# A change to a kernel

A Trainium2 kernel in Tile. Each change is traced through the code before it is run; then its result is given, and at the end why.

## The inputs

From the reference program:

~~~python
D_MODEL = 1024
BATCH = 1
SEQ = 1024
DEPTH = 1
GRID_W = 64
EPS = 1e-6
D_MIX = D_MODEL
NA_HEAD_DIM = 64
NA_WIDTH = D_MIX // 2
NA_HEADS = NA_WIDTH // NA_HEAD_DIM
NA_KH = 8
NA_KW = 16
DN_HEAD_DIM = 128
DN_WIDTH = D_MIX - NA_WIDTH
DN_HEADS = DN_WIDTH // DN_HEAD_DIM
DN_CONV = 5
DN_CHUNK = 64
IN_SIZES = (NA_WIDTH,) * 4 + (DN_WIDTH,) * 4 + (DN_HEADS,) * 4
D_IN = sum(IN_SIZES)
CHUNK = 64
Q_BLOCK = 128
SB_HEADS = 8
SB_HEAD_DIM = D_MODEL // SB_HEADS
SB_WIDTH = SB_HEADS * SB_HEAD_DIM
RET_HEADS = 4
RET_KEY_DIM = D_MODEL // RET_HEADS
RET_VAL_DIM = D_MODEL // RET_HEADS
RET_QK_WIDTH = RET_HEADS * RET_KEY_DIM
RET_WIDTH = RET_HEADS * RET_VAL_DIM
ROPE_BASE = 10000.0
SPLIT_SIZES = (SB_WIDTH, SB_WIDTH, SB_WIDTH, SB_WIDTH,
               RET_QK_WIDTH, RET_QK_WIDTH, RET_WIDTH, RET_WIDTH,
               D_MODEL, D_MODEL)
IN_COLS = sum(SPLIT_SIZES)
SPLIT_POINTS = tuple(int(v) for v in np.cumsum(SPLIT_SIZES)[:-1])
_drawn_inputs = setup_inputs
def setup_inputs(seed=0):
    out = dict(first_inputs(seed))
    for name, value in second_inputs(seed + 1).items():
        if name != "x":
            out[name + "_2"] = value
    return out
def setup_inputs(seed=0):
    import zlib
    import numpy as np
    out = dict(_drawn_inputs(seed))
    spreads = {}
    factors = {'norm_w': 3.753,
     'qk_gain_q': 8.0,
     'qk_gain_k': 8.0,
     'rpb': 41.444,
     'dn_norm_w': 16.819,
     'b_merge_2': 64.0,
     'sb_q_gain_2': 64.0,
     'sb_k_gain_2': 64.0,
     'ret_out_gain_2': 33.24,
     'norm_gain_2': 4.203}
    for name, (base, spread) in spreads.items():
        noise = np.random.default_rng([zlib.crc32(name.encode()), seed]).standard_normal(out[name].shape)
        drawn = base * np.exp(spread * noise) if base else spread * noise
        out[name] = __import__('jax').numpy.asarray(drawn.astype(out[name].dtype))
    for name, factor in factors.items():
        out[name] = (out[name] * factor).astype(out[name].dtype)
    return out
~~~

## The kernel

This version passes the check below. Parts that the changes do not touch are left out, as marked.

~~~python
import math
from contextlib import ExitStack
import numpy as np
import concourse.bass as bass
import concourse.tile as tile
from concourse import mybir
from concourse.masks import make_identity
from concourse._compat import with_exitstack
F32 = mybir.dt.float32
F32R = mybir.dt.float32r
AF = mybir.ActivationFunctionType
ALU = mybir.AluOpType
AX = mybir.AxisListType
PSUM = bass.MemoryType.PSUM
DRAM = bass.MemoryType.DRAM
P = 128
T = 1024
NM = 8
NK = 8
EPS = 1e-6
NEG = -1.0e30
def f32(ap):
    return ap.bitcast(F32)
def na_rs(r):
    return min(max(r - 4, 0), 8)
@with_exitstack
def tile_kernel(ctx: ExitStack, tc: tile.TileContext, I: dict, out: bass.AP, dbg=None, stop=None):
    nc = tc.nc
    dbg = dbg or {}
    def dump(name, ap):
        if name in dbg:
            nc.sync.dma_start(out=dbg[name], in_=ap)
    const = ctx.enter_context(tc.tile_pool(name="const", bufs=1))
    wraw = ctx.enter_context(tc.tile_pool(name="wraw", bufs=3))
    wpool = ctx.enter_context(tc.tile_pool(name="wpool", bufs=10))
    psA = ctx.enter_context(tc.tile_pool(name="psA", bufs=3, space=PSUM))
    psB = ctx.enter_context(tc.tile_pool(name="psB", bufs=1, space=PSUM))
    dram = ctx.enter_context(tc.tile_pool(name="dram", bufs=1, space=DRAM))
    ident = const.tile([P, P], F32, name="ident")
    make_identity(nc, ident)
    def load_const(name, shape, src=None, tl=None):
        t = const.tile(shape, F32, name=tl or ("c_" + name))
        nc.sync.dma_start(out=t, in_=I[name] if src is None else src)
        return t
    def split_unit(src, ncol, pool=None, tag="wu", parts=1):
        raw = (wraw if ncol <= 512 else pool).tile([P, ncol], F32, tag="raw", name="raw", bufs=3)
        dst = raw if parts == 1 else raw.rearrange("p (g c) -> p g c", g=parts)
        nc.sync.dma_start(out=dst, in_=src)
        u = (pool or wpool).tile([P, 2, ncol], F32R, tag=tag, name="wu")
        nc.gpsimd.tensor_scalar(out=u[:, 0, :], in0=raw, scalar1=1.0, scalar2=0.0, op0=ALU.mult, op1=ALU.add)
        nc.gpsimd.tensor_tensor(out=u[:, 1, :], in0=raw, in1=f32(u[:, 0, :]), op=ALU.subtract)
        return u
    def load_units(w, c0, width, parts=1, stride=0, pool=None, tag="wu"):
        us = []
        for k in range(NK):
            rows = w[k * P:(k + 1) * P, :]
            if parts == 1:
                src = rows[:, c0:c0 + width]
            else:
                src = rows[:, c0:c0 + parts * stride].rearrange("p (g s) -> p g s", g=parts)[:, :, :width]
            us.append(split_unit(src, width * parts, pool, tag, parts))
        return us
    PASSES = ((0, 0), (0, 1), (1, 0))
    def bank(tag, w=512):
        if tag == "a":
            return psA.tile([P, w], F32, tag="a", name="acc")
        return psB.tile([P, w], F32, tag=tag, name="p" + tag, bufs=2 if tag == "z" else 1)
    def dense_tok(hT, us, c0, n, order=None):
        order = order or list(range(NM))
        for ms in (order[0:2], order[2:3], order[3:4], order[4:5], order[5:6], order[6:8]):
            accs = [bank("a") for _ in ms]
            for k in range(NK):
                for acc, m in zip(accs, ms):
                    for i, (a, b) in enumerate(PASSES):
                        nc.tensor.matmul(acc[:, :n], lhsT=hT[a][:, k, m * P:(m + 1) * P], rhs=us[k][:, b, c0:c0 + n],
                                         start=(k == 0 and i == 0), stop=(k == NK - 1 and i == 2))
            for a, m in zip(accs, ms):
                yield m, a
    def dense_col(hT, us, c0):
        accs = [bank("a") for _ in range(2)]
        for k in range(NK):
            for i, (a, b) in enumerate(((0, 0), (1, 0), (0, 1))):
                for half in range(2):
                    nc.tensor.matmul(accs[half], lhsT=us[k][:, b, c0:c0 + P], rhs=hT[a][:, k, half * 512:(half + 1) * 512],
                                     start=(k == 0 and i == 0), stop=(k == NK - 1 and i == 2))
        return accs
    def rsqrt_small(dst, src, mul, eps, eshape):
        nc.gpsimd.tensor_scalar(out=dst, in0=src, scalar1=mul, scalar2=eps, op0=ALU.mult, op1=ALU.add)
        nc.gpsimd.tensor_tensor(out=dst, in0=dst, in1=mhalf[:, :eshape], op=ALU.pow)
    class Halves:
        def __init__(self, a, b):
            self.ab = (a, b)
        def __getitem__(self, key):
            p, k, t = key
            if isinstance(k, slice):
                assert k.start // 4 == (k.stop - 1) // 4
                return self.ab[k.start // 4][p, k.start % 4:(k.stop - 1) % 4 + 1, t]
            return self.ab[k // 4][p, k % 4, t]
    def new_halves(name, k):
        return [hpp.tile([P, 4, T], F32R, name=name + x + str(k), tag=x + str(k)) for x in ("hi", "lo")]
    def join(a, b):
        return (Halves(a[0], b[0]), Halves(a[1], b[1]))
    def new_hT(hpool, name):
        hi = hpool.tile([P, NK, T], F32R, name=name + "h", tag="hhi")
        lo = hpool.tile([P, NK, T], F32R, name=name + "l", tag="hlo")
        return (hi, lo)
    tcycle = [0]
    def tbank(tags):
        tcycle[0] += 1
        return bank(tags[tcycle[0] % len(tags)])
    def norm_transpose(hT, xs, m0, gain, tags):
        w = len(xs) * P
        sl = slice(m0 * P, m0 * P + w)
        for k in range(NK):
            pt = tbank(tags)
            for j, x in enumerate(xs):
                nc.tensor.transpose(pt[:, j * P:(j + 1) * P], x[:, k * P:(k + 1) * P], ident)
            nc.scalar.activation(out=hT[0][:, k, sl], in_=pt[:, :w], func=AF.Copy, scale=gain[:, k:k + 1])
            nc.vector.scalar_tensor_tensor(out=hT[1][:, k, sl], in0=pt[:, :w], scalar=gain[:, k:k + 1],
                                           in1=f32(hT[0][:, k, sl]), op0=ALU.mult, op1=ALU.subtract)
    def drain(g):
        for _ in g:
            pass
    def take(g, n):
        for _ in range(n):
            if next(g, None) is None:
                return
    mhalf = const.tile([P, 64], F32, name="mhalf")
    nc.vector.memset(mhalf, -0.5)
    ones2 = const.tile([P, 2], F32, name="ones2")
    nc.vector.memset(ones2, 1.0)
    d_pk = dram.tile([2, NM, P, 4, 4, P], F32, name="d_pk")
    d_v = dram.tile([NM, P, 4, P], F32, name="d_v")
    d_sz = dram.tile([P, NM, 512], F32, name="d_sz")
    d_N = dram.tile([64, P, P], F32, name="d_N")
    d_X = dram.tile([P, 64, 64], F32, name="d_X")
    d_XF = dram.tile([2, NM, P, 4, P], F32, name="d_XF")
    d_g = dram.tile([8, T], F32, name="d_g")
    d_att = dram.tile([P, NM, 512], F32, name="d_att")
    d_x1 = dram.tile([NM, P, T], F32, name="d_x1")
    sm = ctx.enter_context(tc.tile_pool(name="sm", bufs=1))
    hp = tc.tile_pool(name="hp", bufs=1, side="right")
    hpp = hp.__enter__()
    hT = join(new_halves("h1", 0), new_halves("h1", 1))
    norm_w = const.tile([P, NK], F32, name="c_norm_w")
    with tc.tile_pool(name="xp", bufs=8) as xp:
        xts = []
        for m in range(NM):
            xt = xp.tile([P, T], F32, tag="x", name="xt")
# ... lines 150 to 154 left out
        for m in range(NM):
            xt = xts[m]
            xs = xp.tile([P, T], F32, tag="xs", name="xs")
            ss = xp.tile([P, 1], F32, tag="ss", name="ss")
# ... lines 159 to 172 left out
    gates = sm.tile([P, NM, 16], F32, name="gates")
    def emit_dz(acc, m, x):
        zt = na1.tile([P, 256], F32, tag="sq", name="zt", bufs=2)
        nc.scalar.activation(out=zt, in_=acc[:, 0:256], func=AF.Silu)
        nc.gpsimd.tensor_tensor(out=zt.rearrange("p (h d) -> p h d", h=2), in0=zt.rearrange("p (h d) -> p h d", h=2),
                                in1=dnw.unsqueeze(1).to_broadcast([P, 2, P]), op=ALU.mult)
        nc.sync.dma_start(out=d_sz[:, m, x * 256:(x + 1) * 256], in_=zt)
    naA = tc.tile_pool(name="naA", bufs=1, side="right")
    na1 = naA.__enter__()
    us = load_units(I["w_in"], 3840, 272)
    for m, acc in dense_tok(hT, us, 0, 272):
        nc.vector.tensor_copy(out=gates[:, m, :], in_=acc[:, 256:272])
        emit_dz(acc, m, 1)
    gp_ = tc.tile_pool(name="gp", bufs=1)
    gp = gp_.__enter__()
    onesPP = gp.tile([P, P], F32, name="onesPP")
    nc.vector.memset(onesPP, 1.0)
    trile = gp.tile([P, P], F32, name="trile")
    trige = gp.tile([P, P], F32, name="trige")
# ... lines 192 to 194 left out
    beta = sm.tile([P, 8, NM], F32, name="beta")
    graw = gp.tile([P, 8, NM], F32, name="graw")
    t1 = gp.tile([P, 8, NM], F32, name="gt1")
# ... lines 198 to 209 left out
    gc = sm.tile([P, 8, NM], F32, name="gc")
# ... lines 211 to 216 left out
    growt = gp.tile([64, P], F32, name="growt")
    nc.vector.tensor_copy(out=growt, in_=pgt[:64, 0:P])
    nc.sync.dma_start(out=d_g.rearrange("a (n c) -> (a n) c", n=NM), in_=growt)
    el = sm.tile([P, 8, NM], F32, name="el")
    eS = sm.tile([P, 8, NM], F32, name="eS")
    rq = sm.tile([P, 4, NM], F32, name="rq")
    gp_.__exit__(None, None, None)
    with tc.tile_pool(name="dn", bufs=1) as dn:
        for h in range(4):
            kt = dn.tile([P, NM, P], F32, tag="kt", name="kt")
            vt = dn.tile([P, NM, P], F32, tag="sct", name="vt", bufs=2)
            kT = dn.tile([P, T], F32, tag="kT", name="kT")
            us = load_units(I["w_in"], 2048 + 128 * h, 128, parts=3, stride=512)
            sT = []
            for b in range(3):
                pad = dn.tile([P, T + 4], F32, tag="pad", name="pad", bufs=2)
# ... lines 233 to 236 left out
                cv = dn.tile([P, T], F32, tag="cv", name="cv", bufs=2)
# ... lines 238 to 242 left out
                s = dn.tile([P, T], F32, tag="s%d" % b, name="s", bufs=2 if b < 1 else 1)
                nc.scalar.activation(out=s, in_=cv, func=AF.Silu)
                sT.append(s)
            sq = dn.tile([P, T], F32, tag="cv", name="sq", bufs=2)
# ... lines 247 to 253 left out
            ks = dn.tile([P, NM], F32, tag="ks", name="ks", bufs=2)
            junk = dn.tile([P, P], F32, tag="junk", name="junk")
# ... lines 256 to 277 left out
            for d in range(2):
                dh = d * 4 + h
                G = dn.tile([P, NM, P], F32, tag="G", name="G", bufs=2)
# ... lines 281 to 290 left out
                def decay(a, b, sgn, strict, tag):
                    E = dn.tile([P, NM, P], F32, tag=tag, name="E")
                    nc.vector.tensor_tensor(out=E, in0=a, in1=b, op=ALU.subtract)
                    nc.gpsimd.affine_select(out=E, in_=E, pattern=[[0, NM], [sgn, P]],
                                            compare_op=ALU.is_gt if strict else ALU.is_ge, fill=NEG,
                                            base=0, channel_multiplier=-sgn)
                    nc.scalar.activation(out=E, in_=E, func=AF.Exp)
                    return E
# ... lines 299 to 301 left out
                else:
                    E2 = decay(gb, G, 1, True, "E1")
                    nc.vector.tensor_tensor(out=E2, in0=E2, in1=bb, op=ALU.mult)
                    for g in range(2):
# ... lines 306 to 310 left out
                        for dd_, E in enumerate((E0, E2)):
                            N = dn.tile([P, 4, P], F32, tag="IN", name="N", bufs=2)
# ... lines 313 to 317 left out
                    for g in range(2):
# ... lines 319 to 323 left out
                        for dd_, E in enumerate((E0, E1)):
                            IT = dn.tile([P, 4, P], F32, tag="IN", name="IT", bufs=2)
# ... lines 326 to 328 left out
            for d in range(2):
                dh, G = d * 4 + h, Gs[d]
                nc.scalar.activation(out=G, in_=G, func=AF.Exp)
                for f, src in enumerate((kT, sT[0])):
                    sc_t = dn.tile([P, NM, P], F32, tag="sct", name="sct", bufs=2)
# ... lines 334 to 336 left out
                sc_t = dn.tile([P, NM, P], F32, tag="sct", name="sct", bufs=2)
                nc.vector.tensor_tensor(out=sc_t, in0=kt, in1=el[:, dh, :].unsqueeze(2).to_broadcast([P, NM, P]), op=ALU.mult)
                nc.sync.dma_start(out=d_pk[d, :, :, 2, h, :].rearrange("n p c -> p n c"), in_=sc_t)
        us = load_units(I["w_in"], 3584, 256)
        for m, acc in dense_tok(hT, us, 0, 256):
# ... lines 342 to 348 left out
    naB = tc.tile_pool(name="naB", bufs=1, side="right")
    na = naB.__enter__()
    sv = tc.tile_pool(name="sv", bufs=1)
    svp = sv.__enter__()
    def solver():
        X = svp.tile([P, 64, 64], F32, name="X")
        nv = d_N.rearrange("a (b r) (e c) -> a b r e c", b=2, e=2)
        for b in range(2):
            nc.sync.dma_start(out=X[b * 64:(b + 1) * 64], in_=nv[:, b, :, b, :])
        tmp = svp.tile([P, 512], F32, name="svt")
        yield 1
        for j in range(62, 0, -1):
            w = 63 - j
            h = (j + 1) // 2 if j * w > 512 else j
            for r0, r1 in ((0, h), (h, j)):
                if r0 == r1:
                    continue
                n = r1 - r0
                tv = tmp[:, :n * w].rearrange("p (r c) -> p r c", r=n)
                nc.vector.tensor_tensor(out=tv, in0=X[:, r0:r1, j:j + 1].to_broadcast([P, n, w]),
                                        in1=X[:, j:j + 1, j + 1:64].to_broadcast([P, n, w]), op=ALU.mult)
                nc.vector.tensor_tensor(out=X[:, r0:r1, j + 1:64], in0=X[:, r0:r1, j + 1:64], in1=tv, op=ALU.add)
            yield 1
        nc.vector.memset(X.rearrange("p r c -> p (r c)")[:, 0:64 * 64:65], 1.0)
        nc.sync.dma_start(out=d_X.rearrange("p r c -> p (r c)"), in_=X.rearrange("p r c -> p (r c)"))
        yield 1
    namask = na.tile([P, 64], F32, name="namask")
    nc.sync.dma_start(out=namask, in_=I["na_mask"])
    last_na = [None]
    def na_proj(p, hold):
        us = load_units(I["w_in"], 128 * p, 128, parts=4, stride=512)
        qn = na.tile([P, NM, P], F32, tag="qn", name="qn", bufs=2)
        kS = [na.tile([P, T], F32R, tag="kS%d" % hh, name="kS", bufs=2) for hh in range(2)]
        v = na1.tile([P, NM, P], F32, tag="v", name="v", bufs=2)
        z = na1.tile([P, NM, P], F32, tag="z", name="z", bufs=2)
        TB = []
        for hh in range(2):
            tb = na.tile([P, 22, 64], F32, tag="tb", name="tb", bufs=2)
            nc.sync.dma_start(out=tb, in_=I["rpb"][2 * p + hh])
            nc.gpsimd.tensor_tensor(out=tb, in0=tb, in1=namask.unsqueeze(1).to_broadcast([P, 22, 64]), op=ALU.add)
            TB.append(tb)
        hold.append((qn, kS, v, z, TB))
        kns = []
        for m, acc in dense_tok(hT, us, 0, 512):
            j = m % 4
            sq = na1.tile([P, 256], F32, tag="sq", name="sq", bufs=2)
            nc.scalar.activation(out=sq, in_=acc[:, 0:256], func=AF.Square)
            ss = na1.tile([P, 4], F32, tag="ss", name="ss", bufs=2)
            nc.vector.tensor_reduce(out=ss, in_=sq.rearrange("p (h d) -> p h d", h=4), op=ALU.add, axis=AX.X)
            rsqrt_small(ss, ss, 1.0 / 64, EPS, 4)
            nc.scalar.copy(out=v[:, m, :], in_=acc[:, 256:384])
            nc.scalar.copy(out=z[:, m, :], in_=acc[:, 384:512])
            nc.vector.tensor_tensor(out=qn[:, m, :].rearrange("p (h d) -> p h d", h=2),
                                    in0=acc[:, 0:128].rearrange("p (h d) -> p h d", h=2),
                                    in1=ss[:, 0:2].unsqueeze(2).to_broadcast([P, 2, 64]), op=ALU.mult)
            kn = na1.tile([P, 2, 2, 64], F32, tag="kn", name="kn", bufs=4)
# ... lines 405 to 419 left out
        last_na[0] = nc.scalar.activation(out=z, in_=z, func=AF.Silu)
        yield 1
    def na_attn(p, tiles):
        qn, kS, v, z, TB = tiles[p]
        def scores(t, hh, st):
            rl, ru = na_rs(2 * t), na_rs(2 * t + 1)
            b0 = 14 if 2 <= t <= 5 else rl - 2 * t + 6
            if hh == 0:
                qd = na.tile([P, 2, 2, 64], F32, tag="qd", name="qd", bufs=2)
                nc.vector.tensor_copy(out=qd, in_=qn[:, t, :].rearrange("p (h d) -> p h d", h=2).unsqueeze(2).to_broadcast([P, 2, 2, 64]))
                po = bank("op"[t % 2])
                for x in range(2):
                    nc.tensor.transpose(po[:, 256 + x * P:256 + (x + 1) * P], qd[:, x].rearrange("p x d -> p (x d)"), ident)
                qS = na.tile([P, 2, 256], F32R, tag="qS", name="qS", bufs=2)
                nc.scalar.activation(out=qS[:, 0, :], in_=po[:, 256:512], func=AF.Copy, scale=gq)
                nc.vector.scalar_tensor_tensor(out=qS[:, 1, :], in0=po[:, 256:512], scalar=gq, in1=f32(qS[:, 0, :]),
                                               op0=ALU.mult, op1=ALU.subtract)
                q2 = None
                if rl != ru:
                    q2 = na.tile([P, 2, 64], F32, tag="q2", name="q2", bufs=2)
                    nc.scalar.activation(out=q2, in_=po[:, 256:512].rearrange("p (h c) -> p h c", h=2)[:, :, 64:128],
                                         func=AF.Copy, scale=gq)
                rs2 = na.tile([P, 2], F32, tag="rs2", name="rs2", bufs=3)
                st = (po, qS, q2, rs2, rl, ru)
            po, qS, q2, rs2, rl, ru = st
            ps = bank("z")
            for x in range(2):
                nc.tensor.matmul(ps, lhsT=qS[:, x, hh * P:(hh + 1) * P], rhs=kS[hh][:, rl * 64:rl * 64 + 512],
                                 start=(x == 0), stop=(x == 1))
            if rl != ru:
                nc.tensor.matmul(ps[64:128, 0:64], lhsT=q2[:, hh, :], rhs=f32(kS[hh][:, (rl + 8) * 64:(rl + 9) * 64]),
                                 start=True, stop=True)
            s = na.tile([P, 512], F32, tag="s", name="s", bufs=3)
            mx = na.tile([P, 1], F32, tag="mx", name="mx", bufs=4)
            nc.vector.tensor_tensor_reduce(out=s, in0=ps, in1=TB[hh][:, b0:b0 + 8, :].rearrange("p j c -> p (j c)"),
                                           scale=1.0, scalar=-3.0e38, op0=ALU.add, op1=ALU.max, accum_out=mx)
            nc.vector.tensor_scalar_mul(out=mx, in0=mx, scalar1=-1.0)
            nc.scalar.activation(out=s, in_=s, func=AF.Exp, bias=mx, accum_out=rs2[:, hh:hh + 1])
            return st, s
        def values(t, hh, st, s):
            po, qS, q2, rs2, rl, ru = st
            hs = slice(hh * 64, hh * 64 + 64)
            pt = bank("t")
            for i in range(4):
                nc.tensor.transpose(pt[:, i * P:(i + 1) * P], s[:, i * P:(i + 1) * P], ident)
            PT = na.tile([P, 512], F32, tag="PT", name="PT", bufs=2)
            nc.scalar.copy(out=PT, in_=pt)
            v0 = rl // 2
            if rl == ru:
                for i in range(4):
                    nc.tensor.matmul(po[:, hs], lhsT=PT[:, i * P:(i + 1) * P], rhs=v[:, v0 + i, hs],
                                     start=(i == 0), stop=(i == 3))
            else:
                for i in range(1, 4):
                    nc.tensor.matmul(po[:, hs], lhsT=PT[:, i * P:(i + 1) * P], rhs=v[:, v0 + i, hs],
                                     start=(i == 1), stop=False)
                nc.tensor.matmul(po[:, hs], lhsT=PT[64:128, 0:P], rhs=v[64:128, v0, hs], start=False, stop=False)
                nc.tensor.matmul(po[0:64, hs], lhsT=PT[0:64, 0:64], rhs=v[0:64, v0, hs], start=False, stop=True)
                nc.tensor.matmul(po[64:128, hs], lhsT=PT[0:64, 64:P], rhs=v[0:64, v0 + 4, hs], start=False, stop=True)
            if hh == 1:
                nc.vector.reciprocal(out=rs2, in_=rs2)
                for x in range(2):
                    xs_ = slice(x * 64, x * 64 + 64)
                    nc.vector.scalar_tensor_tensor(out=z[:, t, xs_], in0=po[:, xs_], scalar=rs2[:, x:x + 1],
                                                   in1=z[:, t, xs_], op0=ALU.mult, op1=ALU.mult)
        st, prev = None, None
        for t in range(NM):
            for hh in range(2):
                st, s = scores(t, hh, st)
                if prev:
                    values(*prev)
                prev = (t, hh, st, s)
            yield 1
        values(*prev)
        nc.sync.dma_start(out=d_att[:, :, p * P:(p + 1) * P], in_=z)
    sol = solver()
    take(sol, 2)
    cur = []
# ... lines 498 to 508 left out
    sc_ = tc.tile_pool(name="sc", bufs=1)
    sc = sc_.__enter__()
    def merges():
        for dh in range(8):
            d = dh // 4
            tt = sc.tile([P, NM, P], F32, tag="tt", name="tt", bufs=2)
# ... lines 515 to 519 left out
            n12 = sc.tile([64, NM, 64], F32, tag="n12", name="n12")
# ... lines 521 to 524 left out
            x1t = sc.tile([64, 512], F32, tag="x1t", name="x1t")
# ... lines 526 to 530 left out
            wt = sc.tile([P, 512], F32, tag="wt", name="wt")
# ... lines 532 to 537 left out
            if d == 1:
                xf = sc.tile([P, NM, P], F32, tag="xf", name="xf")
# ... lines 540 to 549 left out
    def scan(sc):
        S = [None, None]
        tags = scan_tags
        oacc = hpp.tile([P, NM, 4, P], F32, name="oacc", tag="lo0")
        hv = lambda ap: ap.rearrange("p (h c) -> p h c", h=4)
        def load(i, d):
            n = i if d == 0 else NM - 1 - i
            a = wpool.tile([P, 8, P], F32, tag="wu", name="wsa")
            nc.sync.dma_start(out=a, in_=d_pk[d, n, :, 0:2].rearrange("p f h c -> p (f h) c"))
            c = wpool.tile([P, 8, P], F32, tag="wu", name="wsc")
            nc.sync.dma_start(out=c[:, 0:4, :], in_=d_v[n])
            nc.sync.dma_start(out=c[:, 4:8, :], in_=d_XF[d, n])
            b = wpool.tile([P, 8, P], F32, tag="wu", name="wsb")
            nc.sync.dma_start(out=b, in_=d_pk[d, n, :, 2:4].rearrange("p f h c -> p (f h) c"))
            return n, a, b, c
        def first(i, d, w):
            n, a, b, c = w
            r = c[:, 0:4, :]
            if i > 0:
                p1 = bank(tags[0])
                for h in range(4):
                    nc.tensor.matmul(p1[:, h * P:(h + 1) * P], lhsT=a[:, h, :], rhs=S[d][:, h, :], start=True, stop=True)
                nc.vector.tensor_tensor(out=r, in0=r, in1=hv(p1), op=ALU.subtract)
        def second(i, d, w):
            n, a, b, c = w
            p2 = bank("a")
            for h in range(4):
                nc.tensor.matmul(p2[:, h * P:(h + 1) * P], lhsT=c[:, 4 + h, :], rhs=c[:, h, :], start=True, stop=True)
            nc.scalar.copy(out=c[:, 0:4, :], in_=hv(p2))
        def third(i, d, w):
            n, a, b, c = w
            vn = c[:, 0:4, :]
            So = S[d]
            p5 = bank(tags[2])
            if i > 0:
                for h in range(4):
                    nc.tensor.matmul(p5[:, h * P:(h + 1) * P], lhsT=a[:, 4 + h, :], rhs=So[:, h, :], start=(h == 0), stop=False)
            if i < NM - 1:
                p3 = bank(tags[1])
                for h in range(4):
                    nc.tensor.matmul(p3[:, h * P:(h + 1) * P], lhsT=b[:, h, :], rhs=vn[:, h, :], start=True, stop=True)
                if i == 0:
                    S[d] = sc.tile([P, 4, P], F32, name="S%d" % d)
                    nc.vector.tensor_copy(out=S[d], in_=hv(p3))
                else:
                    for h in range(4):
                        nc.vector.scalar_tensor_tensor(out=S[d][:, h, :], in0=So[:, h, :], scalar=eS[:, d * 4 + h, n:n + 1],
                                                       in1=p3[:, h * P:(h + 1) * P], op0=ALU.mult, op1=ALU.add)
            for h in range(4):
                nc.tensor.matmul(p5[:, h * P:(h + 1) * P], lhsT=b[:, 4 + h, :], rhs=vn[:, h, :], start=(i == 0), stop=(i == 0 or h == 3))
            oo = oacc[:, n, :, :]
            if i < NM // 2:
                nc.scalar.copy(out=oo, in_=hv(p5))
            else:
                nc.vector.tensor_tensor(out=oo, in0=oo, in1=hv(p5), op=ALU.add)
        def gate(n):
            so = sc.tile([P, 4], F32, tag="so", name="so", bufs=2)
            fo = sc.tile([P, 4], F32, tag="fo", name="fo", bufs=2)
            jk = sc.tile([P, P], F32, name="jk")
            sz = sc.tile([P, 512], F32, tag="sz", name="sz", bufs=2)
            nc.sync.dma_start(out=sz, in_=d_sz[:, n, :])
            of = oacc[:, n, :, :]
            for h in range(4):
                nc.scalar.activation(out=jk, in_=of[:, h, :], func=AF.Square, accum_out=so[:, h:h + 1])
            nc.gpsimd.tensor_tensor(out=so, in0=so, in1=rq[:, :, n], op=ALU.mult)
            nc.gpsimd.tensor_tensor(out=so, in0=so, in1=rq[:, :, n], op=ALU.mult)
            rsqrt_small(fo, so, 1.0 / P, EPS, 4)
            nc.gpsimd.tensor_tensor(out=fo, in0=fo, in1=rq[:, :, n], op=ALU.mult)
            for h in range(4):
                nc.vector.scalar_tensor_tensor(out=of[:, h, :], in0=of[:, h, :], scalar=fo[:, h:h + 1],
                                               in1=sz[:, h * P:(h + 1) * P], op0=ALU.mult, op1=ALU.mult)
            yield 1
            po = bank(tags[1])
            for h in range(4):
                nc.tensor.transpose(po[:, h * P:(h + 1) * P], of[:, h, :], ident)
            ns = slice(n * P, (n + 1) * P)
            nc.scalar.copy(out=mT[0][:, 4:8, ns], in_=hv(po))
            nc.vector.tensor_tensor(out=mT[1][:, 4:8, ns], in0=hv(po), in1=f32(mT[0][:, 4:8, ns]), op=ALU.subtract)
            yield 1
        ws = {}
        gq_ = []
        todo = [(i, d) for i in range(NM) for d in range(2)]
        AHEAD = 2
        for x in range(AHEAD):
            ws[todo[x]] = load(*todo[x])
        for x, (i, d) in enumerate(todo):
            first(i, d, ws[i, d])
            if x > 0:
                pi, pd = todo[x - 1]
                third(pi, pd, ws.pop((pi, pd)))
                if pi >= NM // 2:
                    gq_.append(gate(pi if pd == 0 else NM - 1 - pi))
            if x + AHEAD < len(todo):
                ws[todo[x + AHEAD]] = load(*todo[x + AHEAD])
            yield 1
            second(i, d, ws[i, d])
# ... lines 646 to 660 left out
    drain(prj)
    sc_.__exit__(None, None, None)
    mdl = new_halves("md", 1)
    mT = (Halves(None, mdl[0]), Halves(None, mdl[1]))
    sc_ = tc.tile_pool(name="sc2", bufs=1)
    scan_tags = ["a", "a", "a"]
    scn = scan(sc_.__enter__())
    take(scn, 3)
    for t, _ in enumerate(na_attn(3, cur)):
        take(scn, 3)
    scan_tags[:] = ["z", "p", "t"]
    drain(scn)
    sc_.__exit__(None, None, None)
    naB.__exit__(None, None, None)
    naA.__exit__(None, None, None)
    dump("att", d_att)
    hp2 = ctx.enter_context(tc.tile_pool(name="hp2", bufs=1))
    h2T = new_hT(hp2, "h2")
    gain2 = load_const("norm_gain_2", [P, NK])
    ordm = [3, 4, 2, 5, 1, 6, 0, 7]
    with tc.tile_pool(name="dd", bufs=1) as dd:
        mT = join(new_halves("ma", 0), mdl)
        for n in ordm:
            at = dd.tile([P, 512], F32, tag="at", name="at", bufs=2)
            nc.sync.dma_start(out=at, in_=d_att[:, n, :])
            pa = bank("t")
            for k in range(4):
                nc.tensor.transpose(pa[:, k * P:(k + 1) * P], at[:, k * P:(k + 1) * P], ident)
            ns = slice(n * P, (n + 1) * P)
            pav = pa.rearrange("p (k t) -> p k t", k=4)
            nc.scalar.copy(out=mT[0][:, 0:4, ns], in_=pav)
            nc.vector.tensor_tensor(out=mT[1][:, 0:4, ns], in0=pav, in1=f32(mT[0][:, 0:4, ns]), op=ALU.subtract)
        ssx = dd.tile([P, 2, NM], F32, name="ssx")
        rsx = dd.tile([P, NM], F32, name="rsx")
        xa = {}
        for half in range(2):
            us = load_units(I["w_out"], half * 512, 512)
            hs = slice(half * 512, half * 512 + 512)
            order = ordm if half == 0 else list(range(NM))
            for m, acc in dense_tok(mT, us, 0, 512, order=order):
                xin = dd.tile([P, 512], F32, tag="xin", name="xin", bufs=2)
                nc.sync.dma_start(out=xin, in_=I["x"][m * P:(m + 1) * P, hs])
                xo = dd.tile([P, 512], F32, tag="xo", name="xo", bufs=3)
# ... lines 704 to 706 left out
                if half == 1:
                    x0 = dd.tile([P, 512], F32, tag="x0", name="x0", bufs=3)
# ... lines 709 to 732 left out
    NOSYNC = mybir.DependencyInfo(mybir.DependencyClass.NoSync, mybir.DependencyReason.DATA)
    def after(later, earlier):
        tc.add_manual_dep(later.ins, earlier.ins.name, NOSYNC, reason="table order")
# ... lines 736 to 738 left out
    d_sg = dram.tile([16, P, T], F32, name="d_sg")
    mp = ctx.enter_context(tc.tile_pool(name="mp", bufs=1))
    bm = mp.tile([P, 16], F32, name="bm")
    nc.sync.dma_start(out=bm, in_=I["b_merge_2"])
    def merge_logits(q):
        us = load_units(I["w_in_2"], 8192 + 512 * q, 512)
        for b in range(4):
            for half, acc in enumerate(dense_col(h2T, us, b * P)):
                lg = mp.tile([P, 512], F32, tag="lg", name="lg", bufs=2)
                nc.scalar.activation(out=lg, in_=acc, func=AF.Identity, bias=bm[:, 4 * q + b:4 * q + b + 1])
                nc.sync.dma_start(out=d_sg[4 * q + b, :, half * 512:half * 512 + 512], in_=lg)
    d_oa = dram.tile([8, P, T], F32, name="d_oa")
    d_ga = dram.tile([8, P, T], F32, name="d_ga")
# ... lines 752 to 755 left out
    with tc.tile_pool(name="sb", bufs=1) as sb:
        for h in range(8):
            us = load_units(I["w_in_2"], 128 * h, 128, parts=4, stride=1024)
            qk = [[sb.tile([P, T], F32R, tag="%s%d" % (a, b), name="qkt", bufs=2) for b in range(2)] for a in "qk"]
            v = sb.tile([P, NM, P], F32, tag="v", name="v", bufs=2)
            sqs = []
            for m, acc in dense_tok(h2T, us, 0, 384):
                j = m % 4
                sq = sb.tile([P, 256], F32, tag="sq", name="sq", bufs=6)
                nc.scalar.activation(out=sq, in_=acc[:, 0:256], func=AF.Square)
                ss = sb.tile([P, 2], F32, tag="ss", name="ss", bufs=2)
# ... lines 767 to 783 left out
            for half, acc in enumerate(dense_col(h2T, us, 384)):
                gv = sb.tile([P, 512], F32, tag="gv", name="gv", bufs=2)
                nc.scalar.copy(out=gv, in_=acc)
                nc.sync.dma_start(out=d_ga[h, :, half * 512:half * 512 + 512], in_=gv)
            for ib in range(2):
                po = bank("o")
                for i in range(ib * 4, ib * 4 + 4):
                    W = (i + 1) * P
# ... lines 792 to 794 left out
                    for c0, c1 in segs:
# ... lines 796 to 800 left out
                        Z = sb.tile([P, 512], F32, tag="Z", name="Z", bufs=4)
                        nc.scalar.copy(out=Z[:, :w], in_=pz[:, :w])
                        pz = Z
                        A = sb.tile([P, 512], F32, tag="A", name="A", bufs=4)
# ... lines 805 to 813 left out
                        S = sb.tile([P, 512], F32, tag="S", name="S", bufs=3)
# ... lines 815 to 825 left out
                        wT = sb.tile([P, 512], F32, tag="wT", name="wT", bufs=3)
# ... lines 827 to 832 left out
                ov = sb.tile([P, 512], F32, tag="ov", name="ov", bufs=2)
# ... lines 834 to 840 left out
    d_ob = dram.tile([8, P, T], F32, name="d_ob")
    d_gb = dram.tile([8, P, T], F32, name="d_gb")
    with tc.tile_pool(name="rt", bufs=1) as rt:
        cosT = rt.tile([P, T], F32, name="cosT")
        sinT = rt.tile([P, T], F32, name="sinT")
        nc.sync.dma_start(out=cosT, in_=I["cosT"])
        nc.sync.dma_start(out=sinT, in_=I["sinT"])
        rdm = rt.tile([P, 4, P], F32, name="rdm")
        nc.sync.dma_start(out=rdm, in_=I["ret_mask"])
        rdv = rt.tile([P, 4, 3], F32, name="rdv")
        nc.sync.dma_start(out=rdv, in_=I["ret_dec"])
        rgn = rt.tile([P, 8], F32, name="rgn")
        nc.sync.dma_start(out=rgn, in_=I["ret_out_gain_2"])
        def ret_proj(h):
            us = load_units(I["w_in_2"], 4096 + 256 * h, 256, parts=2, stride=1024)
            rot = []
            for a in range(2):
                ro = [rt.tile([P, 2, 512], F32, tag="ro%d" % a, name="ro", bufs=3) for _ in range(2)]
# ... lines 859 to 861 left out
                for half in range(2):
                    hs = slice(half * 512, half * 512 + 512)
                    x0, x1 = ro[half][:, 0, :], ro[half][:, 1, :]
                    ta, tb, tcc = [rt.tile([P, 512], F32, tag="t%d" % i, name="rtmp") for i in range(3)]
# ... lines 866 to 874 left out
            for m, acc in dense_tok(h2T, us, 0, 256):
                if m % 4 == 0:
                    vs.append(rt.tile([P, 4, 256], F32, tag="v", name="v", bufs=3))
                nc.scalar.copy(out=vs[-1][:, m % 4, :], in_=acc[:, :256])
            for b in range(2):
                for half, acc in enumerate(dense_col(h2T, us, 256 + b * P)):
                    gv = mp.tile([P, 512], F32, tag="lg", name="gv", bufs=2)
# ... lines 882 to 884 left out
        def ret_chain(h, tiles):
            qTs, kTs, vs = tiles
            state = None
            for g in range(2):
# ... lines 889 to 894 left out
                wT = rt.tile([P, 4, P], F32, tag="wT", name="wT", bufs=2)
                nc.vector.tensor_tensor(out=wT, in0=psc.rearrange("p (n c) -> p n c", n=4),
                                        in1=rdm[:, h, :].unsqueeze(1).to_broadcast([P, 4, P]), op=ALU.mult)
                kd = rt.tile([P, 4, 256], F32, tag="kd", name="kd")
# ... lines 899 to 906 left out
                ot = rt.tile([P, 4, 256], F32, tag="ot", name="ot")
                for j in range(4):
# ... lines 909 to 915 left out
                    ss = rt.tile([P, 1], F32, tag="ss", name="ss", bufs=2)
                    jk = rt.tile([P, 256], F32, tag="jk", name="jk")
# ... lines 918 to 921 left out
                    if n < NM - 1:
# ... lines 923 to 926 left out
                        ns = rt.tile([P, 2, 256], F32, tag="st", name="st", bufs=2)
# ... lines 928 to 934 left out
                for b in range(2):
# ... lines 936 to 938 left out
                    ob = rt.tile([P, 512], F32, tag="ob", name="ob", bufs=2)
# ... lines 940 to 947 left out
    d_mg = dram.tile([8, P, T], F32, name="d_mg")
    big = ctx.enter_context(tc.tile_pool(name="big", bufs=1))
    mg = ctx.enter_context(tc.tile_pool(name="mg", bufs=1))
    def gated(dst, d_o, d_g, first=False):
        for k in range(NK):
            for half in range(2):
                hs = slice(half * 512, half * 512 + 512)
                ga = mg.tile([P, 512], F32, tag="ga", name="ga", bufs=2)
                oa = mg.tile([P, 512], F32, tag="oa", name="oa", bufs=2)
# ... lines 957 to 964 left out
    oaT = (big.tile([P, NK, T], F32R, name="oah", tag="bh"), big.tile([P, NK, T], F32R, name="oal", tag="bl"))
    gated(oaT, d_oa, d_ga, True)
    def merge_gate(k, hs):
        sg = mg.tile([P, 512], F32, tag="sg", name="sg", bufs=3)
        nc.sync.dma_start(out=sg, in_=d_sg[k, :, hs])
        nc.scalar.activation(out=sg, in_=sg, func=AF.Sigmoid)
        return sg
    for q in range(2):
        us = load_units(I["w_branch_sb_2"], 512 * q, 512)
# ... lines 974 to 981 left out
    mgT = (big.tile([P, NK, T], F32R, name="mgh", tag="bh"), big.tile([P, NK, T], F32R, name="mgl", tag="bl"))
    for q in range(2):
        us = load_units(I["w_branch_ret_2"], 512 * q, 512)
        for b in range(4):
            k = 4 * q + b
            for half, acc in enumerate(dense_col(obT, us, b * P)):
                hs = slice(half * 512, half * 512 + 512)
                sg = merge_gate(8 + k, hs)
                ma = mg.tile([P, 512], F32, tag="ma", name="ma", bufs=2)
# ... lines 991 to 995 left out
    for half in range(2):
        us = load_units(I["w_out_2"], half * 512, 512)
        hs = slice(half * 512, half * 512 + 512)
        for m, acc in dense_tok(mgT, us, 0, 512):
            xi = mg.tile([P, 512], F32, tag="xi", name="xi", bufs=3)
# ... lines 1001 to 1003 left out
def host_arrays(inp):
    A = lambda n: np.asarray(inp[n])
# ... lines 1006 to 1025 left out
    cs = np.clip(cols - 8, 0, 48)
# ... lines 1027 to 1041 left out
    same = (s_ // 64) == (q_ // 64)
# ... lines 1043 to 1055 left out
def kernel(**inputs):
# ... lines 1057 to 1062 left out
    for name, a in host.items():
        arrays[f"in_{name}_dram"] = a
        aps[name] = nc.dram_tensor(f"in_{name}_dram", a.shape, mybir.dt.from_np(a.dtype), kind="ExternalInput").ap()
    out = nc.dram_tensor("out_0_dram", (T, T), F32, kind="ExternalOutput").ap()
# ... lines 1067 to 1071 left out
~~~

## The check

Each version is built for the chip and then run in the instruction-level simulator with its race detector on. The run must end, and the outputs must be finite and agree with the reference within bounds. A version can fail by a data race, a semaphore race, a deadlock, NaN or inf, wrong values, a read of memory that it has not written, or a refusal by the build. The simulator fills memory that was never written with NaN and refuses most reads of bytes that still belong to an earlier tile. Tile gives a tile its slot at its first write; tiles of one tag take their slots in the order in which the code first writes them, while other ready work may be reordered; a deadlock over slots is found when the kernel is built.

## Change 1, to the kernel above

~~~diff
--- before.py
+++ after.py
@@ -136,7 +136,7 @@
     d_X = dram.tile([P, 64, 64], F32, name="d_X")
     d_XF = dram.tile([2, NM, P, 4, P], F32, name="d_XF")
     d_g = dram.tile([8, T], F32, name="d_g")
-    d_att = dram.tile([P, NM, 512], F32, name="d_att")
+    d_att = dram.tile([4, P, T], F32, name="d_att")
     d_x1 = dram.tile([NM, P, T], F32, name="d_x1")
     sm = ctx.enter_context(tc.tile_pool(name="sm", bufs=1))
     hp = tc.tile_pool(name="hp", bufs=1, side="right")
@@ -380,7 +380,7 @@
         qn = na.tile([P, NM, P], F32, tag="qn", name="qn", bufs=2)
         kS = [na.tile([P, T], F32R, tag="kS%d" % hh, name="kS", bufs=2) for hh in range(2)]
         v = na1.tile([P, NM, P], F32, tag="v", name="v", bufs=2)
-        z = na1.tile([P, NM, P], F32, tag="z", name="z", bufs=2)
+        z = na1.tile([P, T], F32, tag="z", name="z", bufs=2)
         TB = []
         for hh in range(2):
             tb = na.tile([P, 22, 64], F32, tag="tb", name="tb", bufs=2)
@@ -389,7 +389,7 @@
             TB.append(tb)
         hold.append((qn, kS, v, z, TB))
         kns = []
-        for m, acc in dense_tok(hT, us, 0, 512):
+        for m, acc in dense_tok(hT, us, 0, 384):
             j = m % 4
             sq = na1.tile([P, 256], F32, tag="sq", name="sq", bufs=2)
             nc.scalar.activation(out=sq, in_=acc[:, 0:256], func=AF.Square)
@@ -397,7 +397,6 @@
             nc.vector.tensor_reduce(out=ss, in_=sq.rearrange("p (h d) -> p h d", h=4), op=ALU.add, axis=AX.X)
             rsqrt_small(ss, ss, 1.0 / 64, EPS, 4)
             nc.scalar.copy(out=v[:, m, :], in_=acc[:, 256:384])
-            nc.scalar.copy(out=z[:, m, :], in_=acc[:, 384:512])
             nc.vector.tensor_tensor(out=qn[:, m, :].rearrange("p (h d) -> p h d", h=2),
                                     in0=acc[:, 0:128].rearrange("p (h d) -> p h d", h=2),
                                     in1=ss[:, 0:2].unsqueeze(2).to_broadcast([P, 2, 64]), op=ALU.mult)
@@ -417,7 +416,8 @@
                                                    in1=f32(kS[hh][64:128, sl]), op0=ALU.mult, op1=ALU.subtract)
                 kns = []
             yield 1
-        last_na[0] = nc.scalar.activation(out=z, in_=z, func=AF.Silu)
+        for half, acc in enumerate(dense_col(hT, us, 384)):
+            last_na[0] = nc.scalar.activation(out=z[:, half * 512:half * 512 + 512], in_=acc, func=AF.Silu)
         yield 1
     def na_attn(p, tiles):
         qn, kS, v, z, TB = tiles[p]
@@ -425,7 +425,7 @@
             rl, ru = na_rs(2 * t), na_rs(2 * t + 1)
             b0 = 14 if 2 <= t <= 5 else rl - 2 * t + 6
             if hh == 0:
-                qd = na.tile([P, 2, 2, 64], F32, tag="qd", name="qd", bufs=2)
+                qd = na.tile([P, 2, 2, 64], F32, tag="qd", name="qd")
                 nc.vector.tensor_copy(out=qd, in_=qn[:, t, :].rearrange("p (h d) -> p h d", h=2).unsqueeze(2).to_broadcast([P, 2, 2, 64]))
                 po = bank("op"[t % 2])
                 for x in range(2):
@@ -456,42 +456,55 @@
             nc.vector.tensor_scalar_mul(out=mx, in0=mx, scalar1=-1.0)
             nc.scalar.activation(out=s, in_=s, func=AF.Exp, bias=mx, accum_out=rs2[:, hh:hh + 1])
             return st, s
-        def values(t, hh, st, s):
-            po, qS, q2, rs2, rl, ru = st
-            hs = slice(hh * 64, hh * 64 + 64)
+        def transposed(s):
             pt = bank("t")
             for i in range(4):
                 nc.tensor.transpose(pt[:, i * P:(i + 1) * P], s[:, i * P:(i + 1) * P], ident)
-            PT = na.tile([P, 512], F32, tag="PT", name="PT", bufs=2)
+            PT = na.tile([P, 512], F32, tag="PT", name="PT", bufs=3)
             nc.scalar.copy(out=PT, in_=pt)
+            return PT
+        def values(t, st, PTs):
+            po, qS, q2, rs2, rl, ru = st
             v0 = rl // 2
-            if rl == ru:
-                for i in range(4):
-                    nc.tensor.matmul(po[:, hs], lhsT=PT[:, i * P:(i + 1) * P], rhs=v[:, v0 + i, hs],
-                                     start=(i == 0), stop=(i == 3))
+            steps = [(slice(0, P), slice(i * P, (i + 1) * P), v0 + i) for i in range(4)]
+            if rl != ru:
+                steps = steps[1:] + [(slice(64, P), slice(0, P), v0)]
+            for x, (ks, cs, vb) in enumerate(steps):
+                for hh in range(2):
+                    hs = slice(hh * 64, hh * 64 + 64)
+                    nc.tensor.matmul(po[hs, 0:P], lhsT=v[ks, vb, hs], rhs=PTs[hh][ks, cs], start=(x == 0), stop=(x == 3))
+            zt = z[:, t * P:(t + 1) * P]
+            if rl != ru:
+                for r in range(2):
+                    for hh in range(2):
+                        hs = slice(hh * 64, hh * 64 + 64)
+                        nc.tensor.matmul(po[hs, P + r * 64:P + r * 64 + 64], lhsT=v[0:64, v0 + 4 * r, hs],
+                                         rhs=PTs[hh][0:64, r * 64:r * 64 + 64], start=True, stop=True)
+            nc.vector.reciprocal(out=rs2, in_=rs2)
+            rb = na.tile([P, 2, 64], F32, tag="rb", name="rb")
+            nc.vector.tensor_copy(out=rb, in_=rs2.unsqueeze(2).to_broadcast([P, 2, 64]))
+            nc.tensor.transpose(po[:, 2 * P:3 * P], rb.rearrange("p h d -> p (h d)"), ident)
+            nc.vector.tensor_tensor(out=zt, in0=po[:, 2 * P:3 * P], in1=zt, op=ALU.mult)
+            if rl != ru:
+                oe = na.tile([P, P], F32, tag="rb", name="oe")
+                nc.scalar.copy(out=oe, in_=po[:, P:2 * P])
+                nc.vector.tensor_tensor(out=oe, in0=po[:, 0:P], in1=oe, op=ALU.add)
+                nc.vector.tensor_tensor(out=zt, in0=oe, in1=zt, op=ALU.mult)
             else:
-                for i in range(1, 4):
-                    nc.tensor.matmul(po[:, hs], lhsT=PT[:, i * P:(i + 1) * P], rhs=v[:, v0 + i, hs],
-                                     start=(i == 1), stop=False)
-                nc.tensor.matmul(po[:, hs], lhsT=PT[64:128, 0:P], rhs=v[64:128, v0, hs], start=False, stop=False)
-                nc.tensor.matmul(po[0:64, hs], lhsT=PT[0:64, 0:64], rhs=v[0:64, v0, hs], start=False, stop=True)
-                nc.tensor.matmul(po[64:128, hs], lhsT=PT[0:64, 64:P], rhs=v[0:64, v0 + 4, hs], start=False, stop=True)
-            if hh == 1:
-                nc.vector.reciprocal(out=rs2, in_=rs2)
-                for x in range(2):
-                    xs_ = slice(x * 64, x * 64 + 64)
-                    nc.vector.scalar_tensor_tensor(out=z[:, t, xs_], in0=po[:, xs_], scalar=rs2[:, x:x + 1],
-                                                   in1=z[:, t, xs_], op0=ALU.mult, op1=ALU.mult)
-        st, prev = None, None
+                nc.vector.tensor_tensor(out=zt, in0=po[:, 0:P], in1=zt, op=ALU.mult)
+        prev = None
         for t in range(NM):
-            for hh in range(2):
-                st, s = scores(t, hh, st)
-                if prev:
-                    values(*prev)
-                prev = (t, hh, st, s)
+            st, s0 = scores(t, 0, None)
+            if prev:
+                PTs = [transposed(prev[2])]
+            st, s1 = scores(t, 1, st)
+            if prev:
+                PTs.append(transposed(prev[3]))
+                values(prev[0], prev[1], PTs)
+            prev = (t, st, s0, s1)
             yield 1
-        values(*prev)
-        nc.sync.dma_start(out=d_att[:, :, p * P:(p + 1) * P], in_=z)
+        values(prev[0], prev[1], [transposed(prev[2]), transposed(prev[3])])
+        nc.sync.dma_start(out=d_att[p], in_=z)
     sol = solver()
     take(sol, 2)
     cur = []
@@ -680,16 +693,11 @@
     ordm = [3, 4, 2, 5, 1, 6, 0, 7]
     with tc.tile_pool(name="dd", bufs=1) as dd:
         mT = join(new_halves("ma", 0), mdl)
-        for n in ordm:
-            at = dd.tile([P, 512], F32, tag="at", name="at", bufs=2)
-            nc.sync.dma_start(out=at, in_=d_att[:, n, :])
-            pa = bank("t")
-            for k in range(4):
-                nc.tensor.transpose(pa[:, k * P:(k + 1) * P], at[:, k * P:(k + 1) * P], ident)
-            ns = slice(n * P, (n + 1) * P)
-            pav = pa.rearrange("p (k t) -> p k t", k=4)
-            nc.scalar.copy(out=mT[0][:, 0:4, ns], in_=pav)
-            nc.vector.tensor_tensor(out=mT[1][:, 0:4, ns], in0=pav, in1=f32(mT[0][:, 0:4, ns]), op=ALU.subtract)
+        for k in range(4):
+            at = dd.tile([P, T], F32, tag="at", name="at")
+            nc.sync.dma_start(out=at, in_=d_att[k])
+            nc.scalar.copy(out=mT[0][:, k, :], in_=at)
+            nc.vector.tensor_tensor(out=mT[1][:, k, :], in0=at, in1=f32(mT[0][:, k, :]), op=ALU.subtract)
         ssx = dd.tile([P, 2, NM], F32, name="ssx")
         rsx = dd.tile([P, NM], F32, name="rsx")
         xa = {}
~~~

### Trace

1. The hunks in order.
- `d_att` becomes `[4, P, T]` in DRAM.
- `z` becomes `[P, T]` (tag "z", `na1`), 4096 B per partition as before.
- `dense_tok` narrows to 384 columns, and the copy of `acc[:, 384:512]` goes.
- `dense_col(hT, us, 384)` feeds two Silu activations into the halves of `z`, using PSUM tag "a".
- `qd` drops from two slots to one.
- `transposed` splits off, and `PT` goes to `bufs=3`.
- `values` writes `po[hs, 0:P]`, `po[hs, P:2P]` and `po[:, 2P:3P]`, and adds `rb` and `oe` under tag "rb" with one slot.
- The loop is reordered, and the store becomes `d_att[p]`.
- The `dd` block loads `d_att[k]` into `at` `[P, T]` without transposes.

2. The new `z`. `load_units(..., parts=4, stride=512)` puts q, k, v, z at columns 0, 128, 256, 384 of each unit. `dense_col` takes `lhsT=us[k][:, b, 384:512]`, so its output has 128 features on partitions and 512 tokens per half. Both halves are written by Silu before `na_attn` reads `z`. Two live "a" tiles fit `bufs=3`. The units `us` stay live slightly longer: 8 of 10 "wu" slots. Are `hT`'s slots still valid? `new_halves("md", 1)` and `oacc` (tag "lo0") reuse them. The printed `drain(prj)` precedes `mdl`, and `scan` starts after it. The driver lines 498 to 508 and 646 to 660 are left out, as are na_proj lines 405 to 419.

3. Rows. `na_rs(r) = min(max(r-4,0),8)` gives (rl, ru): t=0 (0,0), t=1 (0,0), t=2 (0,1), t=3 (2,3), t=4 (4,5), t=5 (6,7), t=6 (8,8), t=7 (8,8). Tiles 2 to 5 take the `rl != ru` branch. The largest `vb` is `v0 + 3 = 7` at t=7, and `v0 + 4 = 7` at t=5, inside `NM = 8`.

4. Arithmetic. The old product was `PT.T @ v`, queries by dims; the new is `v.T @ PT`, dims by queries. For t=3, v0=1, `steps` holds key blocks 1, 2, 3 against `vb` 2, 3, 4, then partitions 64:128 of block 0 against `vb` 1. The extras use `v[0:64, 1, hs]` for queries 0:64 and `v[0:64, 5, hs]` for queries 64:128, which matches the two removed matmuls. `rb[q, h*64+d] = 1/rs2[q, h]` transposes to rows `h*64+d`, columns q, the layout of `zt`. The final `zt` is (main + extra) × 1/sum × silu(z). `mT[0][:, k, :]` wants feature block k by tokens, which is `d_att[k]`.

5. Written-bits in `po`. The Trainium skill ("PSUM — Partial Sum Buffer") says a first matmul clears the bits of the whole bank on the quadrants it writes, leaving data, and that groups in different quadrants are independent. At x=0, hh=0 clears quadrants 0 and 1, and hh=1 clears quadrants 2 and 3, so the interleaved groups leave each other alone. Steps 1 to 3 accumulate. The extras, with `start=True`, come after `stop` and clear bits only: r=1 leaves the r=0 data in columns 128:192 readable. The `rb` transpose overwrites columns 256:384, whose qT content `qS` and `q2` read earlier; the accesses are on one tile and on different engines, which Tile orders. Values survive.

6. Slots.
- `s` (3): trip t=1 writes s0(1) while s0(0) and s1(0) are live, three in all. `transposed(prev[2])` frees s0(0) before s1(1) is written.
- `po` ("o", "p", one slot each): po(0) is finished in trip 1, and po(2) takes "o" in trip 2.
- `PT`: two live of three. `rs2`: two of three. `qd`: its readers are two transposes that need only `po`.
- Tag "rb": `oe` waits for the transpose that reads `rb`. That transpose needs the reciprocal and the copy and does not need `oe`, so no cycle forms. Both tiles are 512 B.
- `at`: one slot, load k+1 waits for the two readers of load k.

7. Space. `naB` changes by −1024 (qd) + 2048 (PT) + 512 (rb) = +1536 B. `dd` holds 4096 B for `at` before and after. The total cannot be formed from the printed lines.

8. Operands. `tensor_tensor(out=zt, in0=po[:, 2P:3P], in1=zt)` and `tensor_tensor(out=oe, in0=po[:, 0:P], in1=oe)` each have one PSUM input, which is why `oe` is copied first. All SBUF inputs start at partition 0. Matmul outputs start at 0 or 64; `lhsT` and `rhs` share start partitions (0 or 64). `v`, `PT` and `rb` are fp32. `po[:, P:2P]` is read only when all four extras have written it.

9. TensorE neighbours in `values` for t=2, in issue order:
- M7: `po[0:64, 0:128]`, operands on partitions 64:128, row tile 64.
- M8: `po[64:128, 0:128]`, row tile 64.
- E1: `po[0:64, 128:192]`, operands on partitions 0:64, row tile 0.
- E2: `po[64:128, 128:192]`, row tile 0, then the r=1 pair.

Do different row tiles write one bank × quadrant with nothing between? The same PSUM page states that two TensorE writes from different row tiles of one tiling mode into one bank × quadrant collide, and that software has to synchronise them. All four are 64×64 tiles: M7 (64,0), M8 (64,64), E1 (0,0), E2 (0,64). M7 and E1 share quadrants 0 and 1 of the bank; M8 and E2 share quadrants 2 and 3. The Trainium skill ("TensorE: Matmul & The Clock Gate") says matmuls start and end in program order, but those on different tile positions run concurrently. Order therefore does not separate them. No instruction of another engine stands between M8 and E1; the reciprocal comes after the extras.

10. Does the passing code contradict this? It issued `po[:, hs]` from `PT[64:128, 0:P]` and next `po[0:64, hs]` from `PT[0:64, 0:64]`, also row tile 64 then row tile 0 in one bank. Two differences show. There the first had 128 output partitions and the second 64, so the tile shapes differed. There the second also accumulated onto the same bytes, a write-after-write dependency that Tile tracks. Now the shapes are equal, and columns 0:128 and 128:192 are disjoint, so no data dependency links M7 to E1, and Tile gives two TensorE instructions on one bank of one tile queue order only. The suspicion stays open and first arises at t=2, during trip 3 of the first `na_attn`.

11. Weighing. Values, written-bits, slots and operands close in steps 2 to 8. The 1536 B of growth could cause a build refusal, which would come first, but nothing printed shows it. The pair M7/E1 (and M8/E2) in bank `po` is present on every schedule, since they are adjacent in TensorE's stream with no wait. The forecast is a PSUM bank conflict between row tiles in `values`; should those matmuls be ordered after all, the version would be expected to pass.

Verdict before the run: it fails with a data race (chance of passing: 42 in 100).

### Result

The version failed with a data race.

~~~text
PsumBankConflict: PSUM bank conflict (core 0): PE WRITE(po_3188) and the earlier PE WRITE(po_3188) both use PSUM bank 3, partitions 0-31, and nothing orders them: the earlier instruction is PE instruction #1657 and engine PE is only synchronized with PE instructions through #1647. PSUM collision: two Tensor Engine matmuls from different row tiles (stationary operands at SBUF partitions 64 and 0, tiling mode 64x64) write the same PSUM bank quadrant (partitions 0-63 and 0-63) without ordering. The PE array runs different row tiles of one tiling mode concurrently; on trn2 this is NRT error 1004 (PSUM_COLLISION) at 4 or more fp32 columns per matmul and silently wrong sums at 1-2 columns.
Prior Instruction I-3357 :  PE Matmult out=[dt.float32@po_3188_set:[[512, 64], [1, 128]]] in=[dt.float32@PT_3333_set+32768:[[512, 64], [1, 128]], dt.float32@v_2568_set+65536:[[1024, 64], [1, 64]]] start_tensor_calc=False stop_tensor_calc=True tile_size=(64, 64) tile_position=(64, 0) 
Current Instruction I-3359 :  PE Matmult out=[dt.float32@po_3188_set+128:[[512, 64], [1, 64]]] in=[dt.float32@PT_3333_set:[[512, 64], [1, 64]], dt.float32@v_2568_set:[[1024, 64], [1, 64]]] start_tensor_calc=True stop_tensor_calc=True tile_size=(64, 64) tile_position=(0, 0) 
~~~

## Trying a fix

Step 9 found this: I-3357, tile position (64, 0), is M7, and I-3359, position (0, 0), is E1, both in `po_3188`, bank 3. The extras need their own bank; tag "t" is free once `transposed(prev[3])` has copied `pt`. No other printed place pairs row tiles so.

~~~diff
--- before.py
+++ after.py
@@ -476,8 +476,9 @@
             zt = z[:, t * P:(t + 1) * P]
             if rl != ru:
+                pe = bank("t")
                 for r in range(2):
                     for hh in range(2):
                         hs = slice(hh * 64, hh * 64 + 64)
-                        nc.tensor.matmul(po[hs, P + r * 64:P + r * 64 + 64], lhsT=v[0:64, v0 + 4 * r, hs],
+                        nc.tensor.matmul(pe[hs, r * 64:r * 64 + 64], lhsT=v[0:64, v0 + 4 * r, hs],
                                          rhs=PTs[hh][0:64, r * 64:r * 64 + 64], start=True, stop=True)
             nc.vector.reciprocal(out=rs2, in_=rs2)
@@ -488,5 +489,5 @@
             if rl != ru:
                 oe = na.tile([P, P], F32, tag="rb", name="oe")
-                nc.scalar.copy(out=oe, in_=po[:, P:2 * P])
+                nc.scalar.copy(out=oe, in_=pe[:, 0:P])
                 nc.vector.tensor_tensor(out=oe, in0=po[:, 0:P], in1=oe, op=ALU.add)
                 nc.vector.tensor_tensor(out=zt, in0=oe, in1=zt, op=ALU.mult)
~~~

Row tile 64 then writes only `po`, and the four extras, all on row tile 0, write only `pe`. The slot of "t" passes from `pt` after its copy to `PT`, and from `pe` after the copy to `oe`, so no cycle forms. No PSUM or SBUF is added. The `rb` transpose after M8 uses the full array, another tiling mode. Wrong values or a race in later, unrun code remain the main risk. Chance of passing: 86 in 100.

The patched version passed the check.

The run confirms that with the extras in a `bank("t")` tile the version ends without a conflict and its values agree; a chip was not tried. The patch cures the fault: row tiles 64 and 0 of the 64x64 tiling mode no longer share a bank here, and M8/E2 is mended with it. It gives up an overlap: "t" has one slot, so on tiles 2 to 5 the next `transposed` waits for the copy to `oe`.

## Why change 1 failed

The Trainium skill ("PSUM — Partial Sum Buffer") states that TensorE writes from different row tiles of one tiling mode into one bank × quadrant collide. Disjoint columns do not help, and queue order does not separate them.

The old kernel also followed row tile 64 with row tile 0 in `po`, but its first output spanned 128 partitions, another tiling mode, which puts that pair outside the rule. With 128 and 64 columns, a chip would be expected to return error 1004 (not run).

The trace in hindsight. Step 9 decided it and holds. Step 10 named two differences that might have let the old kernel escape. The tiling mode is enough under the rule. The other, writing the same bytes, protects nothing, and there step 10 is wrong: the rule goes by bank × quadrant, and Tile gives two TensorE accesses to one bank of one tile queue order only, whatever bytes they write. Step 11 is wrong to call the pairs adjacent: M8 stands between M7 and E1, and E1 between M8 and E2, but neither brings a wait.

The result settles step 7's doubt: the 1536 B (−1024 + 2048 + 512) fitted, since the version built. It also settles the doubt in step 11: nothing ordered the pair. Step 2 rested on left-out driver lines for the life of `hT`; the patched version passed with them as they are. The trace named no second fault, and the passing run shows none.

To carry over. When a change slices matmul operands to start at different row-tile partitions, such as 0 and 64 here, list each matmul's tile size, tile position and output bank × quadrant. Two of one tile size from different row tiles that write one bank × quadrant need different banks or quadrants, or one row tile, or a wait or an explicit drain between them, even where their columns are disjoint.
